# A change to a kernel

A Trainium2 kernel in raw Bass. Each change is traced through the code before it is run; then its result is given, and at the end why.

## The inputs

From the reference program:

~~~python
D_MODEL = 1024
BATCH = 1
SEQ = 128
DEPTH = 2
DEC_BATCH = 1
DEC_SEQ = 512
PAST_LEN = 128
GRID_W = 64
POS_BASE = 10000.0
N_EVEN = (DEPTH + 1) // 2
N_ODD = DEPTH // 2
N_DIR = 2
A_HEADS = 12
A_HEAD_DIM = 64
D_A = A_HEADS * A_HEAD_DIM
DECAY_LORA = 64
AAA_LORA = 64
GATE_LORA = 128
B_GROUPS = 4
B_GROUP_DIM = 64
D_B = B_GROUPS * B_GROUP_DIM
D_C = 512
CONV_WIDTH = 31
D_HEADS = 4
D_HEAD_DIM = 128
D_D = D_HEADS * D_HEAD_DIM
CHUNK = 128
N_EXPERTS = 16
D_EXPERT = 1024
EC_FACTOR = 2
RMS_EPS = 1e-6
LN_EPS = 1e-5
GN_EPS = 64e-5
kernel_name = 'hybrid_rwkv7_fnet_conformer_gmlp_ec_moe_diffusion_step'
~~~

The reference program's inputs, by name, type and shape:

~~~text
x_prompt: float32 [1, 128, 1024]
x_sample: float32 [1, 512, 1024]
state_wkv: float32 [1, 1, 2, 12, 64, 64]
c: float32 [1, 1024]
c_ctx: float32 [1024]
mod_w: float32 [2, 1024, 6144]
mod_b: float32 [2, 6144]
norm_mix: float32 [2, 1024]
norm_ffn: float32 [2, 1024]
final_norm: float32 [1024]
ev_w_in: float32 [1, 1024, 2560]
ev_w_out: float32 [1, 1024, 1024]
ev_mu_rkv: float32 [1, 3, 768]
ev_mu_wag: float32 [1, 3, 1024]
ev_w0: float32 [1, 2, 768]
ev_w1: float32 [1, 2, 1024, 64]
ev_w2: float32 [1, 2, 64, 768]
ev_a0: float32 [1, 2, 768]
ev_a1: float32 [1, 2, 1024, 64]
ev_a2: float32 [1, 2, 64, 768]
ev_g1: float32 [1, 1024, 128]
ev_g2: float32 [1, 128, 768]
ev_k_k: float32 [1, 768]
ev_k_a: float32 [1, 768]
ev_r_k: float32 [1, 12, 64]
ev_gn_w: float32 [1, 768]
ev_gn_b: float32 [1, 768]
od_w_in: float32 [1, 1024, 2048]
od_w_out: float32 [1, 1024, 1024]
od_conv_w: float32 [1, 31, 512]
od_conv_b: float32 [1, 512]
od_cln_g: float32 [1, 512]
od_cln_b: float32 [1, 512]
od_vln_g: float32 [1, 512]
od_vln_b: float32 [1, 512]
od_w_s: float32 [1, 4, 128, 128]
od_b_s: float32 [1, 4, 128]
moe_router: float32 [2, 1024, 16]
moe_router_b: float32 [2, 16]
moe_w_gate: float32 [2, 16, 1024, 1024]
moe_w_up: float32 [2, 16, 1024, 1024]
moe_w_down: float32 [2, 16, 1024, 1024]
~~~

## The kernel

This version passes the check below. Parts that the changes do not touch are left out, as marked.

~~~python
from contextlib import ExitStack, contextmanager
import numpy as np
import concourse.bass as bass
from concourse import mybir
ALU = mybir.AluOpType
ACT = mybir.ActivationFunctionType
AX = mybir.AxisListType
F32 = mybir.dt.float32
F32R = mybir.dt.float32r
U8 = mybir.dt.uint8
U32 = mybir.dt.uint32
P = 128
# ... lines 13 to 16 left out
NT = T // P
# ... lines 18 to 20 left out
HD = 64
# ... lines 22 to 37 left out
for _name, _w in (("ident", 128), ("headones", 128), ("rsel", E + 1), ("dft64", 256), ("posrow", 32), ("poscol", 256), ("tri", 1024), ("eye64", 64), ("sel", 20)):
    CST[_name] = (_n, _n + _w)
    _n += _w
NCST = _n
NKEEP = CST["rsel"][1]
HPV = dict(mu=0, w0=3, a0=5, k_k=7, k_a=8, r_k=9, gn_w=10, gn_b=11)
NHPV = 12
def bcast(ap, axis, n):
    ap = ap.unsqueeze(axis)
    shape = list(ap.shape)
    shape[axis] = n
    return ap.broadcast_to(shape)
def build(nc, t):
    ctx = ExitStack()
    with ctx:
# ... lines 53 to 56 left out
        def sem(name):
            if name.startswith(("slab", "act_done", "dve_done", "pool_done", "sp_done", "pe_done", "swdma")):
                if name not in lasting:
                    lasting[name] = ctx.enter_context(nc.semaphore(name))
                return lasting[name]
            if name not in passing:
                passing[name] = scope[-1].enter_context(nc.semaphore(name))
            return passing[name]
# ... lines 65 to 85 left out
        ps = ctx.enter_context(nc.psum_tensor("ps", [P, 8, 512], F32))
# ... lines 87 to 105 left out
        def routing_weights():
            tables = work["tables"]
            at = NCST - NKEEP - KC * 64 - 32
            return tables[:, at:at + KC * 64].rearrange("p (c r e) -> p c r e", c=KC, r=2), tables[:, at + KC * 64:]
# ... lines 110 to 117 left out
        def fold_router(dve, l):
# ... lines 119 to 124 left out
            for r in range(2):
                dve.tensor_tensor(wg[:, :, r, 0:E], wr, bcast(gain[:, 2 * l + 1, :, r], 2, E), ALU.mult).then_inc(dve_done, 1)
                dve.tensor_tensor(parts[:, r], wr.rearrange("p c e -> p e c"), bcast(mod[:, l, 3, :, r], 1, E), ALU.mult).then_inc(dve_done, 1)
# ... lines 128 to 132 left out
        def keep_route_bias(dve):
# ... lines 134 to 136 left out
            dve.tensor_tensor(route_bias[:, 0:ST], bcast(got[:, 0], 1, ST), bcast(br, 1, ST), ALU.add).then_inc(dve_done, 1)
# ... lines 138 to 141 left out
        def make_diag(pool, l):
            pool.wait_ge(sem("router_read"), 1).then_inc(sem("router_read"), -1)
            for r in range(2):
                pool.tensor_tensor(diag[:, r], bcast(ident, 1, KC), bcast(gain[:, 2 * l + 1, :, r], 2, P), ALU.mult).then_inc(pool_done, 1)
# ... lines 146 to 200 left out
        class Carve:
            def __init__(self, at=0):
                self.at = at
                self.area, self.size = work["area"], work["size"]
            def __call__(self, *shape, parts=P):
                n = int(np.prod(shape))
                ap = self.area[0:parts, self.at:self.at + n]
                self.at += n
                assert self.at <= self.size, self.at
# ... lines 210 to 217 left out
        act_done, dve_done, pool_done, sp_done = (sem(e + "_done") for e in ("act", "dve", "pool", "sp"))
        @contextmanager
        def mixer_memory(layer):
            with ExitStack() as mem:
# ... lines 222 to 224 left out
                m8 = mem.enter_context(nc.sbuf_tensor(f"m8_{layer}", [P, LEVELS, 2, 2 * HD], U8))
# ... lines 226 to 237 left out
        def expert_memory(layer):
            with ExitStack() as mem:
                def tile(name, shape, dt=F32):
                    work[name] = mem.enter_context(nc.sbuf_tensor(f"{name}_{layer}", shape, dt))
# ... lines 242 to 264 left out
        def spread_rates(pe):
            pe.wait_ge(sem("rate_ready"), 1).then_inc(sem("rate_ready"), -1)
            for tt in range(NT):
                last = pe.matmul(pair(0)[:, tt * P:(tt + 1) * P], bcast(tokstat[:, 1, tt], 1, P), ident, start=True, stop=True)
# ... lines 269 to 317 left out
        PAIR0 = (NT * 2 * 2 * 4 * P + NT * 2 * 2 * 2 * HD + NT * 2 * 2 * HD, NT * 2 * 2 * 4 * P + NT * 2 * 2 * 2 * HD + NT * 2 * 2 * HD + KC * 3 * P + 2 * P)
# ... lines 319 to 352 left out
        def mod_turn(pe, parts, bank=6):
# ... lines 354 to 361 left out
        def take_mods(dve, a, b, bank=6):
# ... lines 363 to 366 left out
            for i in range(b - a):
                dve.tensor_tensor(out[:, i], got[:, i], bcast(bias[:, i], 2, 2), ALU.add).then_inc(dve_done, 1)
# ... lines 369 to 371 left out
        def take_gain(dve, l, n):
            part, g = ((1, "norm_mix"), (4, "norm_ffn"))[n]
            dve.scalar_tensor_tensor(gain[:, 2 * l + n], mod[:, l, part], 1.0,
                                        bcast(V(g, 8 * l, 8 * l + 8), 2, 2), ALU.add, ALU.mult).then_inc(dve_done, 1)
            dve.wait_ge(dve_done, 1).then_inc(dve_done, -1)
        def opening():
# ... lines 378 to 392 left out
            m32 = spare[:, D + 2 * T:D + 2 * T + LEVELS * 4 * HD]
# ... lines 394 to 396 left out
            with stage() as block:
# ... lines 398 to 423 left out
                def _(pool):
# ... lines 425 to 435 left out
                    for c in range(KC):
                        g = x[:, c, 0:NS].rearrange("p (r w) -> p r w", w=64)
                        pos = bcast(row[:, c], 2, 64) if c < 4 else bcast(col[:, c - 4], 1, 8)
# ... lines 439 to 512 left out
                    def done(*names):
                        act.wait_ge(act_done, 1).then_inc(act_done, -1)
                        for name in names:
                            act.sem_inc(sem(name), 1)
# ... lines 517 to 546 left out
                    def done(n=1):
                        dve.wait_ge(dve_done, n).then_inc(dve_done, -n)
# ... lines 549 to 583 left out
                        dve.tensor_tensor(h[:, c, NS:T], x[:, c, NS:T], pair(0)[:, NS:T], ALU.mult).then_inc(sem("scaled_d"), 1)
                        if c:
                            prompt(c - 1)
                    prompt(KC - 1)
                    for c in range(KC):
                        mixed(c)
                    dve.wait_ge(sem("half_sigmoid"), 1).then_inc(sem("half_sigmoid"), -1)
                    dve.tensor_scalar(lora[:, 2], lora[:, 2], 0.5, 0.5, ALU.mult, ALU.add).then_inc(dve_done, 1)
                    done()
        def out_weights():
            late = Carve()(3, KC, 256)
            return [Carve(PAIR0[0])(KC, 256)] + [late[:, q] for q in range(3)]
        def load_out(sp, q, w):
            sp.dma_start(out_weights()[q], w[:, q * 256:(q + 1) * 256].rearrange("(c p) n -> p c n", p=P)).then_inc(sem(f"slab{q}"), 16)
        OUT_AT = (3, 2, 0, 1, 2, 0, 1, 2)
        def out_chunk(pe, m, c, first, last):
            mix = work["mix"]
            for a, b in ((0, NS), (NS, T)):
                mm = pe.matmul(pair(OUT_AT[m])[:, a:b], out_weights()[m // 2][:, c, m % 2 * P:(m % 2 + 1) * P], mix[:, (c + 1) % HP if c < HP else c, a:b], start=first, stop=last)
            return mm
        EARLY_OUT = [c for c in range(KC) if c != HP - 1]
        def even_heads():
            mix, lora, wk = work["mix"], work["lora"], work["area"]
            ca = Carve()
            mat = ca(NT, 2, 2, 4, P)
            xx = ca(NT, 2, 2, 2, HD)
            yw = ca(NT, 2, 2, HD)
            us = Carve(ca.at - NT * 4 * HD)(2, NT, P)
            assert ca.at == PAIR0[0]
            win = ca(KC, 3, P)
            w2 = ca(2, P)
            wg = ca(P)
            hpv = ca(NHPV)
            hv = ca(NHPV + 5)
            gnv = ca(2)
            ar = ca(2, NT, 2, P)
            nb = ca(2, NT, P)
            kp = ca(2, NT, P)
            tokm = ca(NT, 4, P)
            vtok = ca(NT, P)
            s0 = ca(2, NT, P)
            rs = ca(4, P)
            bon = ca(T)
            lw0 = ca(T)
            rel = ca(2, NT, P + 1)
            eP = ca(2, NT, P + 1)
            eN = rel
            ec = ca(2, NT)
            ctr = ca(NT)
            stin = ca(2, HD)
            sout = ca(2, HD)
            stmp = ca(2, P)
            ecc = ca(2, NT)
            proj, shf, rkv, kk = x[:, 0:2], x[:, 2:4], x[:, 4:7], x[:, 7]
            lw = (lw0, kk)
            icl = (proj[:, 0], shf[:, 0])
            ysb, yc, ysq, root, gate = proj[:, 0], proj[:, 1], lw0, rkv[:, 1], shf[:, 1]
            place = (1, 0, 1)
            headones = C("headones")
            eye64 = C("eye64")
            tri = C("tri").rearrange("p (z n) -> p z n", z=2)
            lv = work["m8"]
            invT = lambda g, z, hh, lo, hi: xx[lo:hi, g, z, 0, hh]
            inv = lambda g, z, hh, lo, hi: xx[lo:hi, g, 1 - z, 1, hh]
            slotT = lambda z, hh: z * 2 * HD + hh * HD
            slotN = lambda z, hh: (1 - z) * 2 * HD + hh * HD
            zbank = lambda q: (4, 6)[q % 2]
            CORNERS = ((0, 2, 0), (2, NT, 1))
            NZ = LEVELS * NT
            s0f = s0.rearrange("p z t n -> p (z t) n")
            usf = us.rearrange("p z t n -> p (z t) n")
            halves = ((0, NS), (NS, T))
            Q, K, VV = 0, 1, 2
# ... lines 657 to 662 stand in the diff
                def _(sp):
                    wv, w2v = wqkv, wlow
                    stv = t["state"].rearrange("z q p v -> q p z v")
                    outv = t["st_out"].rearrange("z q p v -> q p z v")
                    def load_vectors(i):
                        sp.dma_start(hpv, t["hpv"][bass.ds(i, 1)].rearrange("a p n -> p (a n)")).then_inc(sem("hpv_in"), 16)
                    def load_weights(i):
                        for s in (K, Q, VV):
                            sp.dma_start(win[:, :, s], wv[bass.ds(i, 1), s].rearrange("a p c n -> p (a c) n")).then_inc(sem("win_in"), 16)
                        sp.dma_start(w2, w2v[bass.ds(i, 1), :, 0:2].rearrange("a p s n -> p (a s) n")).then_inc(sem("win_in"), 16)
                    def load_gate(i):
                        sp.dma_start(wg, w2v[bass.ds(i, 1), :, 2].rearrange("a p n -> p (a n)")).then_inc(sem("wg_in"), 16)
                    def load_state(i):
                        sp.dma_start(stin, stv[bass.ds(i, 1)].rearrange("a p z v -> p (a z) v")).then_inc(sem("state_in"), 16)
                    load_vectors(0)
                    load_state(0)
                    load_gate(0)
                    for n in range(HERE + BESIDE + RING, 2 * PARTS):
                        load_mods(sp, n)
                    sp.wait_ge(sem("slab_free"), RING).then_inc(sem("slab_free"), -RING)
                    sp.sem_inc(sem("invT_free"), 1)
                    sp.sem_inc(sem("sout_free"), 1)
                    with sp.Fori(0, HP - 1) as i:
                        sp.wait_ge(sem("hpv_free"), 1).then_inc(sem("hpv_free"), -1)
                        load_vectors(i + 1)
                        sp.wait_ge(sem("win_free"), 1).then_inc(sem("win_free"), -1)
                        load_weights(i + 1)
                        sp.wait_ge(sem("state_free"), 1).then_inc(sem("state_free"), -1)
                        load_state(i + 1)
                        sp.wait_ge(sem("sout_ready"), 1).then_inc(sem("sout_ready"), -1)
                        sp.dma_start(outv[bass.ds(i, 1)].rearrange("a p z v -> p (a z) v"), sout).then_inc(sem("state_out"), 16)
                        sp.wait_ge(sem("state_out"), 16).then_inc(sem("state_out"), -16)
                        sp.sem_inc(sem("sout_free"), 1)
                        sp.wait_ge(sem("wg_free"), 1).then_inc(sem("wg_free"), -1)
                        load_gate(i + 1)
                    sp.wait_ge(sem("hpv_free"), 1).then_inc(sem("hpv_free"), -1)
                    sp.wait_ge(sem("win_free"), 1).then_inc(sem("win_free"), -1)
                    load_out(sp, 0, t["ev_w_out"])
                    sp.wait_ge(sem("state_free"), 1).then_inc(sem("state_free"), -1)
                    sp.wait_ge(sem("sout_ready"), 1).then_inc(sem("sout_ready"), -1)
                    sp.dma_start(outv[HP - 1], sout).then_inc(sem("state_out"), 16)
                    sp.wait_ge(sem("mat_free"), 1).then_inc(sem("mat_free"), -1)
                    for q in range(1, 4):
                        load_out(sp, q, t["ev_w_out"])
                    sp.wait_ge(sem("wg_free"), 1).then_inc(sem("wg_free"), -1)
                    sp.wait_ge(sem("state_out"), 16).then_inc(sem("state_out"), -16)
                @block.tensor
                def _(pe):
                    HALF = ((0, HD), (HD, P))
                    def slot_read(n=1):
                        pe.wait_ge(sem("e_read"), n).then_inc(sem("e_read"), -n)
                    def project(s, q, chunks):
                        for c in chunks:
                            for a, b in halves:
                                last = pe.matmul(pair(q)[:, a:b], win[:, c, s], h[:, c, a:b], start=c == 0, stop=c == KC - 1)
                        if chunks[-1] == KC - 1:
                            last.then_inc(sem("e_ready"), 1)
                    def low_ranks(s, places):
                        for a, b in halves:
                            for z, q in enumerate(places):
                                last = pe.matmul(pair(q)[:, a:b], w2[z * HD:z * HD + HD, s], lora[z * HD:z * HD + HD, s, a:b], start=True, stop=True)
                                if b == T:
                                    last.then_inc(sem("e_ready"), 1)
                    def knorm(q):
# ... lines 727 to 742 left out
                        5: (lambda: slot_read(), lambda: knorm(1), lambda: project(Q, 0, (6, 7))),
                        6: (lambda: slot_read(2), lambda: project(VV, 0, (0, 1))),
                        7: (lambda: project(VV, 0, (2, 3)),),
                        8: (lambda: project(VV, 0, (4, 5)),),
                        9: (lambda: project(VV, 0, (6,)),),
                        10: (lambda: project(VV, 0, (7,)),),
                    }
                    def ahead(n):
                        for piece in FILL.get(n, ()):
                            piece()
                    def y_variance():
                        pe.wait_ge(sem("ysq_ready"), 1).then_inc(sem("ysq_ready"), -1)
                        for a, b in halves:
                            last = pe.matmul(pair(1)[:, a:b], headones, ysq[:, a:b], start=True, stop=True)
                        last.then_inc(sem("yvar_ready"), 1)
                    def old_state(j, bank):
                        pe.wait_ge(sem("s0_ready"), 1).then_inc(sem("s0_ready"), -1)
                        for q, (z, tt) in enumerate(steps[j]):
                            pe.matmul(ps[:, bank, q * P:(q + 1) * P], ar[:, z, tt, 0], s0[:, z, tt], start=True, stop=False)
                            for hh in range(2):
                                lo, hi = hh * HD, hh * HD + HD
                                last = pe.matmul(ps[:, bank, q * P + lo:q * P + hi], mat[:, tt, z, hh, 2], vtok[:, tt, lo:hi], start=False, stop=hh == 1)
                        last.then_inc(sem("r_ready"), 1)
                    def heads(following):
                        n = 0
                        for tt in range(NT):
                            if tt in QUERY_ENDS[:-1]:
                                pe.wait_ge(sem("feat_ready"), 1).then_inc(sem("feat_ready"), -1)
                            for z in range(2):
                                if n == 2:
                                    pe.wait_ge(sem("ymean_read"), 1).then_inc(sem("ymean_read"), -1)
                                if n >= 4:
                                    pe.wait_ge(sem("mat_read"), 2).then_inc(sem("mat_read"), -2)
                                for k, src in enumerate((nb, kp)):
                                    for hh in range(2):
                                        lo, hi = hh * HD, hh * HD + HD
                                        last = pe.matmul(ps[:, 4 + (n + 2 + hh) % 4, k * 256:(k + 1) * 256], src[lo:hi, z, tt], ar[lo:hi, z, tt], start=True, stop=True)
                                last.then_inc(sem("mat_ready"), 2)
                                n += 2
                            if tt == 0:
                                pe.wait_ge(sem("gate_read"), 1).then_inc(sem("gate_read"), -1)
                            if tt >= 2:
                                pe.wait_ge(sem("tok_copied"), 1).then_inc(sem("tok_copied"), -1)
                            for z in range(2):
                                pe.transpose(ps[:, tt % 2, z * P:(z + 1) * P], nb[:, z, tt], ident)
                                last = pe.transpose(ps[:, tt % 2, (2 + z) * P:(3 + z) * P], kp[:, z, tt], ident)
                            last.then_inc(sem("tok_ready"), 1)
                            if tt == 0:
                                bonus()
                            if tt == 3:
                                pe.wait_ge(sem("bonus_read"), 1).then_inc(sem("bonus_read"), -1)
                                for k in range(NT):
                                    last = pe.transpose(pair(1)[:, k * P:(k + 1) * P], rkv[:, VV, k * P:(k + 1) * P], ident)
                                last.then_inc(sem("vtok_ready"), 1)
                        pe.wait_ge(sem("vtok_copied"), 1).then_inc(sem("vtok_copied"), -1)
                        y_variance()
                        pe.wait_ge(sem("mat_read"), 4).then_inc(sem("mat_read"), -4)
                        pe.sem_inc(sem("mat_masked"), 1)
                        pe.wait_ge(sem("tok_copied"), 2).then_inc(sem("tok_copied"), -2)
                        old_state(0, 1)
                        seen = {"x_new": 0, "yw_copied": 0}
                        def upto(name, n):
                            if n > seen[name]:
                                pe.wait_ge(sem(name), n - seen[name]).then_inc(sem(name), seen[name] - n)
# ... lines 807 to 813 stand in the diff
                                for k, (lo, hi) in enumerate(HALF):
                                    to, te = HALF[1 - k]
                                    pe.matmul(ps[to:te, zb, 0:4 * HD].rearrange("p (u n) -> p u n", u=4), eye64[lo:hi],
                                              mat[lo:hi, g, :, :, 0, lo:hi].rearrange("p z h n -> p (z h) n"), start=True, stop=True)
                            for z in range(2):
                                for hh in range(2):
                                    if q >= NT:
                                        for lo, hi in HALF:
                                            pe.matmul(ps[lo:hi, zb, slotT(z, hh):slotT(z, hh) + HD], yw[lo:hi, g, z, hh], invT(g, z, hh, lo, hi), start=True, stop=True)
                                    for k, (lo, hi) in enumerate(HALF):
                                        if q >= NZ - NT and k == z:
                                            continue
                                        to, te = HALF[1 - k] if q >= NT else (lo, hi)
                                        lhs, rhs = (invT(g, z, hh, lo, hi), yw[lo:hi, g, z, hh]) if q >= NT else (mat[lo:hi, g, z, hh, 0, lo:hi], eye64[lo:hi])
                                        last = pe.matmul(ps[to:te, zb + 1, slotN(z, hh):slotN(z, hh) + HD], lhs, rhs, start=True, stop=True)
# ... lines 829 to 835 stand in the diff
                                    for k, (lo, hi) in enumerate(HALF):
                                        to, te = HALF[1 - k]
                                        at = (z * 2 + hh) * HD
                                        last = pe.matmul(ps[to:te, 2 + u % 2, at:at + HD], mat[lo:hi, g, z, hh, 0, lo:hi], inv(g, z, hh, lo, hi), start=True, stop=True)
# ... lines 840 to 846 stand in the diff
                                    to, te = HALF[1 - z]
                                    last = pe.matmul(ps[lo:hi, 2 + u % 2, hh * HD:(hh + 1) * HD], mat[lo:hi, g, z, hh, 0, to:te], inv(g, z, hh, lo, hi), start=True, stop=True)
                            last.then_inc(sem("yw_ready"), 1)
                        def corner(g):
                            upto("yw_copied", NZ - NT + g + 1)
                            first, end, bank = CORNERS[g >= CORNERS[1][0]]
                            for hh in range(2):
                                for z, (lo, hi) in enumerate(HALF):
                                    at = (g - first) * P + hh * HD
                                    last = pe.matmul(ps[lo:hi, bank, at:at + HD], yw[lo:hi, g, 0, hh], invT(g, z, hh, lo, hi), start=True, stop=True)
                            if g == end - 1:
                                last.then_inc(sem("corner_ready"), 1)
                        for q in range(NZ + 2):
                            if q < NZ:
                                correct(q)
                            if 0 <= q - 2 < NZ - NT:
                                middle(q - 2)
                            elif q >= 2:
                                corner_middle(q - 2)
                            if q == NZ:
                                if following:
                                    slot_read()
                                corner(0)
                                corner(1)
                            if q == 1:
                                pe.wait_ge(sem("yvar_read"), 1).then_inc(sem("yvar_read"), -1)
                            if q == 2:
                                pe.wait_ge(sem("r_copied"), 1).then_inc(sem("r_copied"), -1)
                            if following and q == 2:
                                take_weights()
                            if following and q % 3 == 2 and q < 3 * KC:
                                project(K, 0, (q // 3,))
                        corner(2)
                        corner(3)
                        corner(4)
                        if following:
                            low_ranks(0, (2, 1))
                        else:
                            keep_busy(pe, 5, 8)
                        pe.wait_ge(sem("corner_copied"), 2).then_inc(sem("corner_copied"), -2)
                        pe.wait_ge(sem("blocks_copied"), 1).then_inc(sem("blocks_copied"), -1)
                        for j, cells in enumerate(steps):
                            if j:
                                old_state(j, 6)
                                if following:
                                    ahead(3 * j)
                                pe.wait_ge(sem("r_copied"), 1).then_inc(sem("r_copied"), -1)
                            for q, (z, tt) in enumerate(cells):
                                for hh in range(2):
                                    lo, hi = hh * HD, hh * HD + HD
                                    last = pe.matmul(ps[:, 7, q * P + lo:q * P + hi], mat[:, tt, z, hh, 0], rs[:, q, lo:hi], start=True, stop=True)
                            last.then_inc(sem("u_ready"), 1)
                            if following:
                                ahead(3 * j + 1)
                            if not following:
                                keep_busy(pe, 5, 3)
                            pe.wait_ge(sem("u_copied"), 1).then_inc(sem("u_copied"), -1)
                            if j == ST - 1:
                                break
                            if j == 1:
                                pe.wait_ge(sem("s_read"), 1).then_inc(sem("s_read"), -1)
                            for q, (z, tt) in enumerate(cells):
                                pe.matmul(ps[:, 4, q * P:(q + 1) * P], tokm[:, tt, 2 + z], vtok[:, tt], start=True, stop=False)
# ... lines 910 to 915 left out
                        for tt in range(NT):
# ... lines 917 to 920 left out
                            for z in range(2):
                                for hh, (lo, hi) in enumerate(HALF):
                                    pe.matmul(pair(3)[lo:hi, tt * P:(tt + 1) * P], us[:, z, tt, lo:hi], mat[:, tt, z, hh, 1], start=False, stop=False)
                            if tt == 0:
                                pe.wait_ge(sem("mat_joined"), 1).then_inc(sem("mat_joined"), -1)
                            for hh, (lo, hi) in enumerate(HALF):
                                last = pe.matmul(pair(3)[lo:hi, tt * P:(tt + 1) * P], vtok[:, tt, lo:hi], mat[:, tt, 0, hh, 3], start=False, stop=True)
# ... lines 928 to 970 left out
                def _(act):
                    def done(*names):
                        act.wait_ge(act_done, 1).then_inc(act_done, -1)
                        for name in names:
                            act.sem_inc(sem(name), 1)
# ... lines 976 to 1021 left out
                    def y_root():
                        act.wait_ge(sem("yvar_ready"), 1).then_inc(sem("yvar_ready"), -1)
                        act.activation(root, pair(1), ACT.Sqrt, scale=1.0 / HD, bias=eps[:, 2:3]).then_inc(act_done, 1)
                        done("yroot_ready")
                    def heads(following):
# ... lines 1027 to 1037 left out
                        for u in range(NZ):
                            g, w = u % NT, 4 * HD if u < NZ - NT else 2 * HD
                            act.wait_ge(sem("yw_ready"), 1).then_inc(sem("yw_ready"), -1)
                            act.activation(yw[:, g].rearrange("p z h n -> p (z h n)")[:, 0:w], ps[:, 2 + u % 2, 0:w], ACT.Copy).then_inc(sem("yw_copied"), 1)
# ... lines 1042 to 1045 left out
                        for first, end, bank in CORNERS:
                            n = end - first
                            act.wait_ge(sem("corner_ready"), 1).then_inc(sem("corner_ready"), -1)
                            act.activation(mat[0:HD, first:end, 0, :, 0, HD:P], ps[0:HD, bank, 0:n * P].rearrange("p (t h n) -> p t h n", t=n, h=2), ACT.Copy).then_inc(act_done, 1)
                            act.activation(mat[HD:P, first:end, 1, :, 0, 0:HD], ps[HD:P, bank, 0:n * P].rearrange("p (t h n) -> p t h n", t=n, h=2), ACT.Copy).then_inc(act_done, 1)
# ... lines 1051 to 1120 left out
                def _(pool):
# ... lines 1122 to 1125 left out
                    with pool.Fori(0, HP) as i:
# ... lines 1127 to 1136 left out
                        pool.tensor_copy(xx.rearrange("p g z k h n -> p (g z k h) n"), bcast(eye64, 1, NT * 8)).then_inc(pool_done, 1)
# ... lines 1138 to 1144 left out
                def _(dve):
                    def done(n=1):
                        dve.wait_ge(dve_done, n).then_inc(dve_done, -n)
# ... lines 1148 to 1158 left out
                    def decay(z, lw=lw):
# ... lines 1160 to 1167 left out
                        dve.tensor_tensor(rel[:, z, :, 1:P + 1], rel[:, z, :, 1:P + 1], bcast(ctr, 2, P), ALU.subtract).then_inc(dve_done, 1)
# ... lines 1169 to 1234 left out
                        dve.sem_inc(sem("feat_ready"), 1)
                        if k == len(QUERY_ENDS) - 2:
                            dve.sem_inc(sem("invT_free"), 2 if following else 1)
                    def y_centred():
                        dve.wait_ge(sem("ymean_ready"), 1).then_inc(sem("ymean_ready"), -1)
                        dve.scalar_tensor_tensor(yc, pair(2), -1.0 / HD, ysb, ALU.mult, ALU.add).then_inc(dve_done, 1)
                        done()
                        dve.sem_inc(sem("yc_ready"), 1)
                    def y_rate(k):
                        if k == 0:
                            dve.wait_ge(sem("yroot_ready"), 1).then_inc(sem("yroot_ready"), -1)
                        dve.reciprocal(root[:, k * 160:(k + 1) * 160], root[:, k * 160:(k + 1) * 160]).then_inc(dve_done, 1)
                        done()
                    def y_scaled():
                        dve.tensor_tensor(yc, yc, root, ALU.mult).then_inc(dve_done, 1)
                        done()
                    def y_shifted():
                        dve.tensor_scalar(yc, yc, gnv[:, 0:1], gnv[:, 1:2], ALU.mult, ALU.add).then_inc(dve_done, 1)
                        done()
                        dve.tensor_tensor(yc, yc, bon, ALU.add).then_inc(dve_done, 1)
                        done()
                    def y_gated(slot):
                        dve.wait_ge(sem("gate_copied"), 1).then_inc(sem("gate_copied"), -1)
                        dve.tensor_tensor(mix[:, slot].rearrange("p a n -> p (a n)"), yc, gate, ALU.mult).then_inc(dve_done, 1)
                        done()
                    def bonus():
                        dve.wait_ge(sem("bonus_copied"), 1).then_inc(sem("bonus_copied"), -1)
                        dve.tensor_tensor(bon, shf[:, 0], rkv[:, VV], ALU.mult).then_inc(dve_done, 1)
                        dve.tensor_copy(gnv, hv[:, HPV["gn_w"]:HPV["gn_w"] + 2]).then_inc(dve_done, 1)
                        done(2)
                    def tail(n, i):
                        if n < 4:
                            y_rate(n)
                        elif n == 4:
                            y_scaled()
                        elif n == 5:
                            y_shifted()
                        elif n == 6:
                            y_gated(slice(i, i + 1))
                        else:
                            bonus()
                            dve.sem_inc(sem("tail_done"), 1)
                    def old_states():
                        dve.wait_ge(sem("state_in"), 16).then_inc(sem("state_in"), -16)
                        for hh in range(2):
                            lo, hi = hh * HD, hh * HD + HD
                            dve.tensor_scalar(s0[lo:hi, 0, 0, lo:hi], stin[lo:hi, 0], ec[lo:hi, 0, 0:1], None, ALU.mult).then_inc(dve_done, 1)
                            dve.tensor_scalar(s0[lo:hi, 1, ST - 1, lo:hi], stin[lo:hi, 1], ec[lo:hi, 1, ST - 1:ST], None, ALU.mult).then_inc(dve_done, 1)
                        dve.tensor_tensor(ecc[:, 0, 1:ST], ec[:, 0, 0:ST - 1], ec[:, 0, 1:ST], ALU.mult).then_inc(dve_done, 1)
                        dve.tensor_tensor(ecc[:, 1, 0:ST - 1], ec[:, 1, 0:ST - 1], ec[:, 1, 1:ST], ALU.mult).then_inc(dve_done, 1)
                        done(6)
                        dve.sem_inc(sem("s0_ready"), 1)
                        dve.sem_inc(sem("state_free"), 1)
                    def heads(i, following):
                        n = 0
                        for tt in range(NT):
                            for z in range(2):
                                for hh in range(2):
                                    dve.wait_ge(sem("mat_ready"), 1).then_inc(sem("mat_ready"), -1)
                                    dve.tensor_tensor(mat[:, tt, z, hh].rearrange("p k n -> p (k n)"), ps[:, 4 + (n + 2) % 4], tri[:, z], ALU.mult).then_inc(sem("mat_read"), 1)
                                    n += 1
                            if tt == 0:
                                old_states()
                        dve.wait_ge(sem("invT_reset"), 1).then_inc(sem("invT_reset"), -1)
# ... lines 1299 to 1309 stand in the diff
                            for g in range(NT):
                                dve.tensor_copy(mat[lo:hi, g, :, :, 0, lo:hi], xx[P - hi:P - lo, g, :, 0]).then_inc(dve_done, 1)
                        done(2 * NT)
                        dve.sem_inc(sem("blocks_copied"), 1)
                        def advance(j):
                            dve.wait_ge(sem("s_ready"), 1).then_inc(sem("s_ready"), -1)
                            if j == 0:
                                dve.wait_ge(sem("sout_free"), 1).then_inc(sem("sout_free"), -1)
                            dve.tensor_tensor(stmp[:, 0:2], ps[:, 4, 0:2 * P].rearrange("p (u n) -> p u n", u=2), cells_of(s0f, j), ALU.add).then_inc(dve_done, 1)
                            done()
                            for z, nx in ((0, j + 1), (1, ST - 2 - j)):
                                dve.scalar_tensor_tensor(s0[:, z, nx], stmp[:, z], ecc[:, z, nx:nx + 1], headones, ALU.mult, ALU.mult).then_inc(dve_done, 1)
                            done(2)
                            dve.sem_inc(sem("s0_ready"), 1)
                            if j == 0:
                                for hh in range(2):
                                    lo, hi = hh * HD, hh * HD + HD
                                    for z in range(2):
                                        dve.tensor_scalar(sout[lo:hi, z], ps[lo:hi, 4, (2 + z) * P + lo:(2 + z) * P + hi], ec[lo:hi, z, ST:ST + 1], None, ALU.mult).then_inc(dve_done, 1)
                                done(4)
                                dve.sem_inc(sem("sout_ready"), 1)
                                dve.sem_inc(sem("s_read"), 1)
                        if following:
                            vectors()
                            shift(K)
                            decay(0)
                        advance(0)
                        if following:
                            decay(1)
                            key_features(0)
                        advance(1)
                        if following:
                            key_features(1)
                            normed_k()
                        advance(2)
                        if following:
                            norm_features(0)
                            norm_features(1)
                            shift(Q)
                            key_queries(True)
                            shift(VV)
                            bonus_input()
                            queries(0, True)
                        y_centred()
                        dve.sem_inc(sem("ymean_read"), 1)
                        if following:
                            queries(1, True)
                        if not following:
                            for k in range(4):
                                y_rate(k)
                            y_scaled()
                            y_shifted()
                            y_gated(slice(0, 1))
                    dve.wait_ge(sem("s0_zero"), 1).then_inc(sem("s0_zero"), -1)
                    vectors()
                    shift(K)
                    decay(0)
                    decay(1, (lw0, bon))
                    key_features(0)
                    key_features(1)
                    normed_k()
                    norm_features(0)
                    norm_features(1)
                    shift(Q)
# ... lines 1374 to 1449 left out
        def routing(l):
# ... lines 1451 to 1528 left out
            def route_vector(dve):
                def done(n=1):
                    dve.wait_ge(dve_done, n).then_inc(dve_done, -n)
# ... lines 1532 to 1537 left out
                dve.tensor_tensor(lg, route_sums()[:, :, 0:E], bcast(tokstat[:, 1], 2, E), ALU.mult).then_inc(dve_done, 1)
# ... lines 1539 to 1543 left out
                dve.tensor_tensor(lg, lg, bcast(mx, 2, E), ALU.subtract).then_inc(sem("lg_ready"), 1)
# ... lines 1545 to 1549 left out
                dve.tensor_tensor(aff, aff, bcast(mx, 2, E), ALU.mult).then_inc(sem("aff_ready"), 1)
# ... lines 1551 to 1555 left out
                def at(n):
                    return (80 if n < CAPP // 8 else 32 + E), slice(8 * n, 8 * n + 8)
                def where(n):
                    top, k = at(n)
                    dve.max_index(pick[0:top, k], m8v[0:top, k], left[0:top, n % 3]).then_inc(dve_done, 1)
                for n in range(CAPS // 8):
                    top, k = at(n)
# ... lines 1563 to 1587 left out
                dve.copy_predicated(idx[0:CAPS, 0:E], first_wins, idx_a).then_inc(dve_done, 1)
# ... lines 1589 to 1594 left out
        def experts(l):
# ... lines 1596 to 1622 left out
            with stage() as block:
# ... lines 1624 to 1696 left out
                def _(pe):
# ... lines 1698 to 1700 left out
                    def samples(m, c):
                        kind, ee = MATRICES[m]
                        for to, taken in ((0, "y_low"), (64, "y_high")):
                            last = pe.matmul(ps[to:to + CAPS, bank_of(kind, ee)], XS[ee][:, c, 0:CAPS], raw[:, slot(l, 2 * m + c // 4), c % 4, 8 * to:8 * to + 512],
                                             start=c == 0, stop=c == KC - 1, tile_position=(0, to))
                            if c == 0 and to == 0 and m % 2 == 0:
# ... lines 1707 to 1710 left out
                    def prompts(m, c):
                        kind, ee = MATRICES[m]
                        for to in range(0, P, 32):
                            last = pe.matmul(ps[to:to + 32, bank_of(kind, ee) + 1, 0:256], XS[ee][:, c, CAPS:], raw[:, slot(l, 2 * m + c // 4), c % 4, 8 * to:8 * to + 256],
                                             start=c == 0, stop=c == KC - 1, tile_position=(0, to))
                            if c == 0 and to == 0 and m % 2 == 1:
# ... lines 1717 to 1770 left out
                    for q in range(4):
# ... lines 1772 to 1783 left out
                        for k in range(2):
                            at = 32 * (2 * k + q // 2)
                            last = pe.matmul(sum_place(2 * q + k)[:, NS:T], last_y[at:at + CAPP, 512 + q % 2 * P:512 + (q % 2 + 1) * P], slot_hot[at:at + CAPP, NS:T], start=False, stop=True, tile_position=(at, 0))
# ... lines 1787 to 1833 left out
                def _(dve):
# ... lines 1835 to 1848 left out
                    def shift_xs(ee):
                        dve.wait_ge(sem("xs_turned"), 1).then_inc(sem("xs_turned"), -1)
                        dve.sem_inc(sem(f"xtok{ee}_free"), 1)
                        for r, a, b in ((0, 0, CAPS), (1, CAPS, CAP)):
                            dve.tensor_tensor(XS[ee][:, :, a:b], across(4 * ee)[:, :, a:b], bcast(mod[:, l, 3, :, r], 2, b - a), ALU.add).then_inc(dve_done, 1)
# ... lines 1854 to 1912 left out
        def odd_mixer():
# ... lines 1914 to 1924 left out
            assert cv.at <= LOW
# ... lines 1926 to 1944 left out
            with stage() as block:
# ... lines 1946 to 1957 left out
                def _(pe):
# ... lines 1959 to 1986 left out
                    def mixed(hd):
                        q = take("dve")
                        for a, n in ((0, 4), (NS, 1)):
                            pe.matmul(place(q)[:, a:a + n * P].rearrange("p (t n) -> p t n", n=P), ones[0:1, :], bcast(bs[:, hd], 1, n), start=True, stop=False)
# ... lines 1991 to 2170 left out
                def _(dve):
# ... lines 2172 to 2191 left out
                    def taps(c, first, last):
                        for k in range(first, last):
                            src = xp[:, c, k:k + WO]
                            to = acc[:, c] if k % 2 == 0 else acc2
                            if k >= 2:
                                dve.wait_ge(sem("tap"), 1).then_inc(sem("tap"), -1)
                            if k == 0:
                                dve.tensor_scalar(to, src, cw[:, c, 0:1], V("conv_b", c, c + 1), ALU.mult, ALU.add).then_inc(sem("tap"), 1)
                            elif k == 1:
                                dve.tensor_scalar(to, src, cw[:, c, 1:2], None, ALU.mult).then_inc(sem("tap"), 1)
                            else:
                                dve.scalar_tensor_tensor(to, src, cw[:, c, k:k + 1], to, ALU.mult, ALU.add).then_inc(sem("tap"), 1)
# ... lines 2204 to 2282 left out
def _constants():
# ... lines 2284 to 2286 left out
        lo, hi = CST[name]
        cst[:, lo:hi] = np.asarray(a, np.float32).reshape(P, hi - lo)
    put("ident", np.eye(P))
    put("headones", (p[:, None] // HD == p[None, :] // HD))
# ... lines 2291 to 2305 left out
    put("eye64", np.tile(np.eye(HD), (2, 1)))
    put("sel", np.tile(np.eye(32)[:, 0:20], (4, 1)))
    m8 = np.zeros((P, LEVELS, 2, HD), np.float32)
    si, ti = s % HD, np.arange(HD)[None, :]
    for lev in range(LEVELS):
        b = 2 ** lev
        same = (si // (2 * b) == ti // (2 * b)) & (si // b != ti // b)
        m8[:, lev, 0] = same & (si < ti)
        m8[:, lev, 1] = same & (si > ti)
# ... lines 2315 to 2317 left out
        both = np.stack([np.cos(a), np.sin(a)], axis=1) / np.sqrt(n * 64.0)
# ... lines 2319 to 2321 left out
def kernel(**inputs):
# ... lines 2323 to 2337 left out
    arrays = {
# ... lines 2339 to 2341 left out
        "state": a["state_wkv"][0, 0].transpose(0, 1, 3, 2).reshape(2, HP, P, HD),
# ... lines 2343 to 2354 left out
    t["st_out"] = nc.dram_tensor("out_state", (2, HP, P, HD), F32, kind="ExternalOutput").ap()
# ... lines 2356 to 2361 left out
    state = np.asarray(r["out_state"]).reshape(2, 2 * HP, HD, HD).transpose(0, 1, 3, 2)
    return np.ascontiguousarray(y[NS:])[None], np.ascontiguousarray(y[:NS])[None], np.ascontiguousarray(state)[None, None]
~~~

## The check

Each version is built for the chip and then run in the instruction-level simulator with its race detector on. The run must end, and the outputs must be finite and agree with the reference within bounds. A version can fail by a data race, a semaphore race, a deadlock, NaN or inf, wrong values, a read of memory that it has not written, or a refusal by the build. The simulator fills memory that was never written with NaN and refuses most reads of bytes that still belong to an earlier tile.

## Change 1, to the kernel above

~~~diff
--- before.py
+++ after.py
@@ -657,6 +657,9 @@
             QUERY_ENDS = (0, 3, NT)
             def cells_of(ap, j):
                 return ap[:, j:NT + ST - j:NT + ST - 1 - 2 * j]
+            def changed(ap, z, lev):
+                b = 2 ** lev
+                return ap.rearrange("p k (u s n) -> p k u s n", s=2, n=b)[:, :, :, 1 - z]
             steps = [[(0, j), (1, ST - 1 - j)] + ([(0, ST), (1, ST)] if j == 0 else []) for j in range(ST)]
             with stage() as block:
                 @block.sync
@@ -807,7 +810,7 @@
                                 seen[name] = n
                         def correct(q):
                             g, zb = q % NT, zbank(q)
-                            upto("x_new", q - 1)
+                            upto("x_new", 2 * (q - 1))
                             if q >= NT:
                                 upto("yw_copied", q - NT + 1)
                             if q < NT:
@@ -829,7 +832,7 @@
                             last.then_inc(sem("z_ready"), 1)
                         def middle(u):
                             g = u % NT
-                            upto("x_new", u + 1)
+                            upto("x_new", 2 * (u + 1))
                             upto("yw_copied", u - 1)
                             for z in range(2):
                                 for hh in range(2):
@@ -840,7 +843,7 @@
                             last.then_inc(sem("yw_ready"), 1)
                         def corner_middle(u):
                             g = u % NT
-                            upto("x_new", u + 1)
+                            upto("x_new", 2 * (u + 1))
                             upto("yw_copied", u - 1)
                             for hh in range(2):
                                 for z, (lo, hi) in enumerate(HALF):
@@ -1299,11 +1302,14 @@
                         for q in range(NZ):
                             g = q % NT
                             dve.wait_ge(sem("z_ready"), 1).then_inc(sem("z_ready"), -1)
-                            dve.copy_predicated(xx[:, g].rearrange("p z k h n -> p z k (h n)"), bcast(lv[:, q // NT], 2, 2),
-                                                ps[:, zbank(q):zbank(q) + 2, 0:4 * HD].rearrange("p k (z n) -> p z k n", z=2)).then_inc(sem("x_new") if q < NZ - NT else dve_done, 1)
+                            lev = q // NT
+                            for z in range(2):
+                                at = z * 2 * HD
+                                dve.copy_predicated(changed(xx[:, g, z].rearrange("p k h n -> p k (h n)"), z, lev), changed(bcast(lv[:, lev, z], 1, 2), z, lev),
+                                                    changed(ps[:, zbank(q):zbank(q) + 2, at:at + 2 * HD], z, lev)).then_inc(sem("x_new") if q < NZ - NT else dve_done, 1)
                             if q >= NZ - NT:
-                                done()
-                                dve.sem_inc(sem("x_new"), 1)
+                                done(2)
+                                dve.sem_inc(sem("x_new"), 2)
                             if q % 3 == 2 and q < 3 * KC:
                                 tail(q // 3, i)
                         for lo, hi in ((0, HD), (HD, P)):
~~~

### Trace

**1. The hunks, in order.**
- Hunk 1 adds `changed(ap, z, lev)`. It views a `[P, k, 128]` operand as `p k u s n` with n = 2^lev and keeps s = 1 - z.
- Hunk 2, `correct(q)`: the PE target on `x_new` goes from q - 1 to 2(q - 1). It guards PSUM banks `zbank(q)` and `zbank(q)+1`, that is 4, 5 or 6, 7.
- Hunk 3, `middle(u)`: the target becomes 2(u + 1).
- Hunk 4, `corner_middle(u)`: the same target.
- Hunk 5: one DVE `copy_predicated` over both z becomes two, one per z, on `xx[:, g, z]`, mask `lv[:, lev, z]` and PSUM columns `at:at+128`. The last level uses `done(2)` and `sem_inc(x_new, 2)`.

**2. Shapes of the new operands.**
NT is 5 (T = 640: 512 samples and 128 prompt tokens). `xx[:, g, z]` is `[P, 2, 2, 64]`, merged to `[P, 2, 128]`. The mask `lv[:, lev, z]` is `[P, 128]`, and `bcast(..., 1, 2)` gives `[P, 2, 128]` with step 0 on k. The PSUM slice is `[P, 2, 128]`. After `changed`:
- lev 0 (b = 1): u = 64, giving `[P, 2, 64, 1]` for all three.
- lev 3 (b = 8): u = 8, giving `[P, 2, 8, 8]`.
- lev 5 (b = 32): u = 2, giving `[P, 2, 2, 32]`.

All three shapes agree each time, and 2b divides 64, so no group straddles the two heads.

**3. Is any operand illegal for the Vector engine?**
Each has a partition dimension and at most three free ones, with steps such as 512, 2b and 1 in PSUM. The removed instruction also needed three on its PSUM side (z step 128, k step 512, n). Partitions still come from dim 0 alone. The fp32 start moves by b elements or by 128 elements, so it stays a multiple of 4 bytes. The uint8 mask may start anywhere, as the Trainium skill's SBUF page says of 1-byte dtypes. Only one tensor is read from PSUM; mask and output lie in SBUF and both start at partition 0. Nothing here calls for a refusal.

**4. Does the narrowed column set drop an element the mask would copy?**
The mask is built as `same = (si // (2b) == ti // (2b)) & (si // b != ti // b)`, with `m8[:, lev, 0] = same & (si < ti)` and `m8[:, lev, 1] = same & (si > ti)`. For z = 0, si < ti in different halves of one 2b group puts ti in the upper half, s = 1 = 1 - z. With b = 2, si = 1 allows ti = 2, 3: both are s = 1. For z = 1, ti is in the lower half, s = 0 = 1 - z. With b = 32, si = 40 allows ti = 0..31, which is s = 0. Every nonzero mask element is therefore inside the view. The doubling of 64 columns to the 128 of the tile is in left-out lines. The old instruction used that same tile against `(h n)`, and the new view keeps the column order.

**5. Does k = 1 need the opposite half?**
`inv` for direction z sits at `xx[.., 1 - z, 1, hh]`, and its product is written at `slotN(z, hh) = (1 - z) * 2 * HD + hh * HD` in bank `zb + 1`. The index into `xx` and the PSUM column block therefore use the same z', and the old mask was chosen by z' for both k. With z' = 1, `at` = 128 addresses `xx[:, g, 1]` and columns 128:256 of both banks, just as `p k (z n) -> p z k n` did. The elements copied are exactly the old set.

**6. The x_new count, by hand.**
For q < NZ - NT each of two copies adds 1 on completion, so 2 per q.
- `correct(0)` targets -2 and `correct(1)` targets 0: no wait, since `seen` is 0.
- `correct(2)` targets 2, meaning both copies of q = 0, before rewriting banks 4 and 5.
- `middle(0)` at q = 2 targets 2: already seen.
- `correct(3)` targets 4: both copies of q = 1 have released banks 6 and 7.
- q = 17: target 32, the 32 copies of q = 0..15.
- End: `corner_middle(NZ - 1)` targets 2·NZ.

The producer gives 2(NZ - NT) + 2·NT = 2·NZ. The semaphore returns to 0 for the next trip of the head loop, with no leftover and no starvation.

**7. Can a wait be met by the wrong increments?**
A step waits for 2, and the outstanding increments come from one engine. The Vector queue is strict FIFO, and the first copy of q + 1 lies behind the second of q. At the boundary q = NZ - NT, the plain `sem_inc` is issued only after `done(2)`, which waits for copies queued behind those of q - 1. An early `sem_inc` passing an unfinished copy is closed by that `done(2)`.

**8. dve_done on the last level.**
Both copies add to `dve_done`, and `done(2)` takes both. Each tail piece ends in its own `done`, so no count is left over. In the sample q = NZ - NT: 0 → 2 → 0, then `x_new` += 2. An old `done()` of 1 would have left a residue; it was changed.

**9. Are the two copies a hazard to each other or to neighbours?**
They write `xx[:, g, 0]` and `xx[:, g, 1]`, which are disjoint, and read disjoint PSUM columns. No wait is needed between them. The next write to the same `xx[:, g]` is at q + 5, behind `z_ready` of `correct(q + 5)`. PE reached that point only after `x_new` ≥ 2(q + 4), which covers q. PE reads of `xx` in `middle(q)` are issued before `correct(q + 5)`, and matmuls complete in order, so the `z_ready` on its last matmul covers them. The `z_ready` wait stands before the z loop and guards both copies. After the loop the `tensor_copy` out of `xx` follows `done(2)` of every last-level q.

**10. PSUM banks in flight.**
While DVE reads 4 and 5 for q, PE may write 6 and 7 for q + 1. `correct(q + 2)` returns to 4 and 5 only after 2(q + 1) increments, meaning the second copy of q as well. Had the target remained q + 1, the bank could have been rewritten under a read; the doubled target closes it. `keep_busy(pe, 5, 8)` and `low_ranks` come after the 2·NZ wait.

**11. Unwritten bytes and names.**
The new copies read a subset of the PSUM bytes read before, and the unchanged columns of `xx` keep what the `eye64` reset or an earlier level wrote. `changed` is defined in `even_heads` before the block, while `lev` and `at` are local. `sem_inc` with 2 has a printed precedent on `invT_free`. No other printed line waits on `x_new`; left-out ones cannot be judged.

**12. Weighing.**
No fault was found. The riskiest new access is the second copy's read of banks `zb`, `zb+1` against `correct(q + 2)`, closed by `upto("x_new", 2 * (q - 1))`. The forecast is that the version passes, with a small residual doubt about the builder's handling of the strided broadcast mask.

Verdict before the run: it passes the check (chance of passing: 90 in 100).

### Result

The version passed the check. It also gave the right result on a Trainium2 chip.

## Why change 1 passed

A near version failed with a data race:

~~~text
PsumBankConflict: PSUM bank conflict (core 0): DVE READ(ps) and the earlier PE WRITE(ps) both use PSUM bank 4, partitions 0-31, and nothing orders them: the earlier instruction is PE instruction #505 and engine DVE is only synchronized with PE instructions through #493.
Prior Instruction I-1135 :  PE Matmult out=[dt.float32@ps_set+2304:[[4096, 64], [1, 256]]] in=[dt.float32@wk_0_set+2078784:[[32416, 64], [512, 4], [1, 64]], dt.float32@tables_0_set+107296:[[1652, 64], [1, 64]]] start_tensor_calc=True stop_tensor_calc=True tile_size=(64, 64) tile_position=(64, 0) 
[cut]
~~~

From that version to this one (the hunks that bear on the fault; 2 others are left out):

~~~diff
--- before.py
+++ after.py
@@ -649,5 +649,4 @@
             slotN = lambda z, hh: (1 - z) * 2 * HD + hh * HD
             zbank = lambda q: (4, 6)[q % 2]
-            zcol = lambda q: q // 2 % 2 * 4 * HD
             CORNERS = ((0, 2, 0), (2, NT, 1))
             NZ = LEVELS * NT
@@ -811,6 +810,6 @@
                                 seen[name] = n
                         def correct(q):
-                            g, zb, zc = q % NT, zbank(q), zcol(q)
-                            upto("x_new", 2 * (q - 3))
+                            g, zb = q % NT, zbank(q)
+                            upto("x_new", 2 * (q - 1))
                             if q >= NT:
                                 upto("yw_copied", q - NT + 1)
@@ -818,5 +817,5 @@
                                 for k, (lo, hi) in enumerate(HALF):
                                     to, te = HALF[1 - k]
-                                    pe.matmul(ps[to:te, zb, zc:zc + 4 * HD].rearrange("p (u n) -> p u n", u=4), eye64[lo:hi],
+                                    pe.matmul(ps[to:te, zb, 0:4 * HD].rearrange("p (u n) -> p u n", u=4), eye64[lo:hi],
                                               mat[lo:hi, g, :, :, 0, lo:hi].rearrange("p z h n -> p (z h) n"), start=True, stop=True)
                             for z in range(2):
@@ -1306,5 +1305,5 @@
                             lev = q // NT
                             for z in range(2):
-                                at = zcol(q) + z * 2 * HD
+                                at = z * 2 * HD
                                 dve.copy_predicated(changed(xx[:, g, z].rearrange("p k h n -> p k (h n)"), z, lev), changed(bcast(lv[:, lev, z], 1, 2), z, lev),
                                                     changed(ps[:, zbank(q):zbank(q) + 2, at:at + 2 * HD], z, lev)).then_inc(sem("x_new") if q < NZ - NT else dve_done, 1)
~~~

Splitting the copy could most easily break the reuse of PSUM banks. `zbank` alternates between 4 and 6, so `correct(q + 2)` writes the pair of banks that the two copies of q read. Each copy below the last level now adds 1 to `x_new`. `upto("x_new", 2 * (q - 1))` makes `correct(2)` wait for 2, both copies of q = 0. The last level adds 2 after `done(2)`, so the total is 2·NZ, twice the old NZ, and it meets the target of `corner_middle(NZ - 1)`.

The near version waited for `2 * (q - 3)`, which is -2 at q = 2, and moved the output by `zcol`, 256 columns. Its message shows a PE write at `ps_set+2304`: bank 4 begins at 2048, so this is column 256. With the `eye64` operand, used only for q < NT, that is `correct(2)`. The DVE read is likely a copy of q = 0, in columns 0 to 255; the message does not name it.

The bytes differ, but the bank and partitions 0-31 are the same. The message's rule is that two engines' uses of one bank and quadrant must be ordered. The Trainium skill's PSUM page agrees: colliding accesses raise `PSUM_COLLISION` even at disjoint columns. The mask loses nothing either, since its nonzero columns all have s = 1 - z.

The trace in hindsight. The forecast was right. Steps 6 and 10 decided it: target 2 at `correct(2)`, and banks 4 and 5 rewritten only after both copies of q. Steps 4 and 5 cover the dropped columns; step 4 left the doubling of the mask to left-out lines, and the pass settles that and the builder's handling of the strided broadcast mask. Step 11 left unseen waits on `x_new` open; the pass shows none that upsets the count.

To carry over. When one PSUM read is split into several that each increment a semaphore, recount the writer's wait so that it covers every read of that bank and quadrant. Moving the next write to other columns of the same bank does not replace that wait.
